# A change to a kernel

A Trainium2 kernel in Tile for eight cores. Each change is traced through the code before it is run; then its result is given, and at the end why.

## The reference

~~~python
import jax, jax.numpy as jnp
from jax import lax
import numpy as np
D_MODEL = 1024
BATCH = 1
SEQ = 1024
DEPTH = 2
CHUNK = 64
Q_BLOCK = 2 * CHUNK
N_MIXERS = 2
CONV_WIDTH = 3
MIX_WIDTH = D_MODEL
SB_HEADS = 16
SB_HEAD_DIM = MIX_WIDTH // SB_HEADS
N_MEM = 256
MEM_HEADS = 4
MEM_HEAD_DIM = 128
MEM_WIDTH = MEM_HEADS * MEM_HEAD_DIM
IN_WIDTH = 3 * MIX_WIDTH + MEM_WIDTH
OUT_WIDTH = MIX_WIDTH + MEM_WIDTH
D_FF = -(-(8 * D_MODEL) // (3 * 256)) * 256
N_CONV_LAYERS = (DEPTH + N_MIXERS - 1) // N_MIXERS
EPS = 1e-6
kernel_name = "hybrid_shortconv_stickbreaking_memxattn"
def rmsnorm(x, g):
    xf = x.astype(jnp.float32)
    y = xf * lax.rsqrt(jnp.mean(xf * xf, axis=-1, keepdims=True) + EPS)
    return (y * g.astype(jnp.float32)).astype(x.dtype)
def short_conv_mixer(b_gate, c_gate, u, w_conv):
    y = c_gate * u
    y = lax.conv_general_dilated(
        y, w_conv[:, None, :].astype(y.dtype),
        window_strides=(1,),
        padding=[(CONV_WIDTH - 1, 0)],
        dimension_numbers=("NWC", "WIO", "NWC"),
        feature_group_count=y.shape[-1])
    return b_gate * y
def stick_breaking_attention(q, k, v):
    b, h, s, dh = q.shape
    n_blk = s // Q_BLOCK
    scale = dh ** -0.5
    kf = k.astype(jnp.float32)
    vf = v.astype(jnp.float32)
    q_blocks = q.astype(jnp.float32).reshape(b, h, n_blk, Q_BLOCK, dh).transpose(2, 0, 1, 3, 4)
    key_pos = jnp.arange(s)
    def block(args):
        qb, t0 = args
        t = t0 + jnp.arange(Q_BLOCK)
        mask = key_pos[None, :] < t[:, None]
        z = jnp.einsum("bhqd,bhkd->bhqk", qb, kf) * scale
        log_keep = jnp.where(mask, jax.nn.log_sigmoid(-z), 0.0)
        later = lax.cumsum(log_keep, axis=3, reverse=True) - log_keep
        log_a = jax.nn.log_sigmoid(z) + later
        a = jnp.where(mask, jnp.exp(log_a), 0.0)
        return jnp.einsum("bhqk,bhkd->bhqd", a, vf)
    out = lax.map(block, (q_blocks, jnp.arange(n_blk) * Q_BLOCK))
    return out.transpose(1, 2, 0, 3, 4).reshape(b, h, s, dh).astype(q.dtype)
def memory_cross_attention(q, mem_kv, g_q, g_k):
    b, s, _ = q.shape
    m = mem_kv.shape[1]
    k, v = jnp.split(mem_kv, 2, axis=-1)
    qh = rmsnorm(q.reshape(b, s, MEM_HEADS, MEM_HEAD_DIM), g_q)
    kh = rmsnorm(k.reshape(b, m, MEM_HEADS, MEM_HEAD_DIM), g_k)
    vh = v.reshape(b, m, MEM_HEADS, MEM_HEAD_DIM)
    scores = jnp.einsum("bshd,bmhd->bhsm", qh, kh).astype(jnp.float32) * (MEM_HEAD_DIM ** -0.5)
    p = jax.nn.softmax(scores, axis=-1).astype(vh.dtype)
    o = jnp.einsum("bhsm,bmhd->bshd", p, vh)
    return o.reshape(b, s, MEM_WIDTH)
def setup_float32(seed: int = 0) -> dict:
    key = jax.random.key(0)
    ks = jax.random.split(key, 13)
    f32 = jnp.float32
    x = jax.random.normal(ks[0], (BATCH, SEQ, D_MODEL), f32)
    mem = jax.random.normal(ks[1], (BATCH, N_MEM, D_MODEL), f32)
    w_in = jax.random.normal(ks[2], (DEPTH, D_MODEL, IN_WIDTH), f32) * D_MODEL ** -0.5
    w_out = jax.random.normal(ks[3], (DEPTH, OUT_WIDTH, D_MODEL), f32) * OUT_WIDTH ** -0.5
    w_mem_kv = jax.random.normal(ks[4], (DEPTH, D_MODEL, 2 * MEM_WIDTH), f32) * D_MODEL ** -0.5
    w_conv = jax.random.normal(ks[5], (N_CONV_LAYERS, CONV_WIDTH, MIX_WIDTH), f32) * CONV_WIDTH ** -0.5
    w_ffn_in = jax.random.normal(ks[6], (DEPTH, D_MODEL, 2 * D_FF), f32) * D_MODEL ** -0.5
    w_ffn_out = jax.random.normal(ks[7], (DEPTH, D_FF, D_MODEL), f32) * D_FF ** -0.5
    g_mix = 1.0 + 0.02 * jax.random.normal(ks[8], (DEPTH, D_MODEL), f32)
    g_mem = 1.0 + 0.02 * jax.random.normal(ks[9], (DEPTH, D_MODEL), f32)
    g_ffn = 1.0 + 0.02 * jax.random.normal(ks[10], (DEPTH, D_MODEL), f32)
    g_q = 1.0 + 0.02 * jax.random.normal(ks[11], (DEPTH, MEM_HEAD_DIM), f32)
    g_k = 1.0 + 0.02 * jax.random.normal(ks[12], (DEPTH, MEM_HEAD_DIM), f32)
    return {"x": x, "mem": mem, "w_in": w_in, "w_out": w_out, "w_mem_kv": w_mem_kv,
            "w_conv": w_conv, "w_ffn_in": w_ffn_in, "w_ffn_out": w_ffn_out,
            "g_mix": g_mix, "g_mem": g_mem, "g_ffn": g_ffn, "g_q": g_q, "g_k": g_k}
def reference_float32(x, mem, w_in, w_out, w_mem_kv, w_conv, w_ffn_in, w_ffn_out,
              g_mix, g_mem, g_ffn, g_q, g_k):
    b, s, _ = x.shape
    for i in range(DEPTH):
        h = rmsnorm(x, g_mix[i])
        proj = h @ w_in[i]
        p0, p1, p2 = jnp.split(proj[..., :3 * MIX_WIDTH], 3, axis=-1)
        q_mem = proj[..., 3 * MIX_WIDTH:]
        if i % N_MIXERS == 0:
            mixed = short_conv_mixer(p0, p1, p2, w_conv[i // N_MIXERS])
        else:
            def heads(t):
                return t.reshape(b, s, SB_HEADS, SB_HEAD_DIM).transpose(0, 2, 1, 3)
            o = stick_breaking_attention(heads(p0), heads(p1), heads(p2))
            mixed = o.transpose(0, 2, 1, 3).reshape(b, s, MIX_WIDTH)
        mem_kv = rmsnorm(mem, g_mem[i]) @ w_mem_kv[i]
        mem_out = memory_cross_attention(q_mem, mem_kv, g_q[i], g_k[i])
        x = x + jnp.concatenate([mixed, mem_out], axis=-1) @ w_out[i]
        h = rmsnorm(x, g_ffn[i])
        gate, up = jnp.split(h @ w_ffn_in[i], 2, axis=-1)
        x = x + (jax.nn.silu(gate) * up) @ w_ffn_out[i]
    return x
_drawn_inputs = setup_float32
def setup_float32(seed=0):
    import zlib
    import numpy as np
    out = dict(_drawn_inputs(seed))
    spreads = {}
    factors = {'g_mem': 8.0, 'g_ffn': 3.366, 'g_q': 8.0, 'g_k': 8.0}
    for name, (base, spread) in spreads.items():
        noise = np.random.default_rng([zlib.crc32(name.encode()), seed]).standard_normal(out[name].shape)
        drawn = base * np.exp(spread * noise) if base else spread * noise
        out[name] = __import__('jax').numpy.asarray(drawn.astype(out[name].dtype))
    for name, factor in factors.items():
        out[name] = (out[name] * factor).astype(out[name].dtype)
    return out
def setup_inputs():
    return {k: jnp.asarray(v).astype(jnp.bfloat16) for k, v in setup_float32(0).items()}
def reference(**inputs):
    out = reference_float32(**{k: v.astype(jnp.float32) for k, v in inputs.items()})
    return jax.tree.map(lambda v: v.astype(jnp.bfloat16), out)
~~~

## The kernel

This version passes the check below. Parts that the changes do not touch are left out, as marked.

~~~python
from concourse import mybir
import concourse.bass as bass
BF = mybir.dt.bfloat16
F32 = mybir.dt.float32
I32 = mybir.dt.int32
AF = mybir.ActivationFunctionType
ALU = mybir.AluOpType
AX = mybir.AxisListType
ALL = ("core_a", "core_b", "hbm")
EPS = 1e-6
NEG = -1e30
def input_shard_spec():
# ... lines 13 to 17 left out
def kernel(tc, ins, outs):
    nc = tc.nc
    x, mem = ins["x"][0], ins["mem"][0]
    out = outs[0][0]
    pid = nc.partition_id()
    par = pid % 2
# ... lines 24 to 26 left out
    dv, ac, pe, gp, sp = nc.vector, nc.scalar, nc.tensor, nc.gpsimd, nc.sync
    with tc.sbuf_pool(name="wts", bufs=1) as wp, \
# ... lines 29 to 31 left out
        def acc(name="acc"):
            return pp.tile([128, 512], F32, name=name, tag="acc", bufs=5)
        def small(shape, dt, name="sm"):
            return pp.tile(shape, dt, name=name, tag="sm", bufs=3)
        xrt = ap.tile([128, 16, 512], BF, name="xrt")
        xr = [xrt[:, 8 * h:8 * h + 8, :] for h in range(2)]
        xv = xrt[:].rearrange("p a b -> p (a b)").rearrange("p (R k f) -> p R k f", R=8, k=8)
        x1 = [ap.tile([128, 8, 512], BF, name=f"x1{h}") for h in range(2)]
        hb = [[ap.tile([128, 8, 512], BF, name=f"hb{h}{t}") for t in range(3)] for h in range(2)]
        mx = [hb[h][0] for h in range(2)]
        mo = [hb[h][1][:].rearrange("p a b -> p (a b)").rearrange("p (t r f) -> p t r f", t=2, r=8) for h in range(2)]
        ssx = ap.tile([128, 8], F32, name="ssx")
        ssr = [[ap.tile([128, 8, 4], F32, name=f"ssr{h}{i}") for i in range(3)] for h in range(2)]
        def flat(t, lo, n):
            return t[:, lo:lo + n, :].rearrange("p a b -> p (a b)")
        identf = ap.tile([128, 128], F32, name="identf")
        ident = ap.tile([128, 128], BF, name="ident")
# ... lines 49 to 51 left out
        onesb = ap.tile([128, 1], BF, name="onesb")
        c128 = ap.tile([128, 1], F32, name="c128")
        for t in (ident, identf):
            dv.memset(t[:], 0.0)
            gp.affine_select(t[:], t[:], pattern=[[-1, 128]], compare_op=ALU.not_equal, fill=1.0, base=0, channel_multiplier=1)
        dv.memset(negm[:], 0.0)
# ... lines 58 to 71 stand in the diff
        nsem = [0]
        def bcast(dst, src, pattern, mode="repeat"):
            s = cc.sems[nsem[0]]
# ... lines 75 to 92 stand in the diff
            raw = wk.tile([128, 8, 256], BF, name="kvraw", tag="kvraw", bufs=1)
            if after is not None:
                gate(raw, after)
            for s in range(2):
                sp.dma_start(
# ... lines 98 to 119 stand in the diff
                gate(t, after)
            sp.dma_start(out=t[:], in_=ins["w_out"][l].rearrange("(k p) n -> p k n", p=128))
            return t
        def load_f1(l, after=None):
            t = wp.tile([128, 8, 768], BF, name="wf1", tag="wf1")
            if after is not None:
                gate(t, after)
            for s in range(2):
                sp.dma_start(out=t[:, :, s * 256:(s + 1) * 256],
                             in_=ins["w_ffn_in"][l][:, bass.ds(pid * 256 + s * 2816, 256)].rearrange("(k p) n -> p k n", p=128))
            for s in range(2):
                sp.dma_start(out=t[:, :, 512 + s * 128:640 + s * 128],
                             in_=ins["w_ffn_in"][l][:, bass.ds(ch2 * 128 + s * 2816, 128)].rearrange("(k p) n -> p k n", p=128))
            return t
        def load_f2(l, after=None):
            t = wp.tile([128, 22, 128], BF, name="wf2", tag="wf2")
            if after is not None:
# ... lines 137 to 169 stand in the diff
            ps = acc("warm")
            for _ in range(n):
                pe.matmul(ps[:], wz[:, 0:128], wz[:], start=True, stop=True)
        warm(7)
# ... lines 174 to 180 stand in the diff
                pe.transpose(tp[:, k, :], memn[:, t, k * 128:(k + 1) * 128], ident[:])
            dv.tensor_copy(memT[:, :, t * 128:(t + 1) * 128], tp[:])
        def fold_tiles():
            return [wk.tile([128, 8, 256], BF, name=n, tag=n, bufs=1) for n in ("kvhi", "kvlo")]
        def fold_lo(l, raw, hi, lo, k):
            dv.scalar_tensor_tensor(lo[:, k, :], in0=raw[:, k, :], scalar=gmemf[:, l, k:k + 1], in1=hi[:, k, :], op0=ALU.mult, op1=ALU.subtract)
        def mem_kv(l, fold):
            vh = ap.tile([128, 2, 128], BF, name=f"vh{l}")
            vl = ap.tile([128, 2, 128], BF, name=f"vl{l}") if l == 0 else None
            khT = ap.tile([128, 256], F32, name=f"khT{l}")
# ... lines 191 to 217 stand in the diff
                dv.tensor_scalar(kn[:], pss[t][:, 0:128], rk[:, t:t + 1], None, op0=ALU.mult)
                kns.append(kn)
            yield
            for t in range(2):
                tp = small([128, 128], F32, "tpk")
                pe.transpose(tp[:], kns[t][:], identf[:])
                dv.tensor_scalar(khT[:, t * 128:(t + 1) * 128], tp[:], gqk[:, l:l + 1], None, op0=ALU.mult)
            yield
        xo = [ap.tile([128, 512], F32, name=f"xo{h}") for h in range(2)]
        xog = [ap.tile([128, 512], F32, name=f"xog{h}") for h in range(2)]
        def split_cols(cols):
            hl = wk.tile([128, 2, 4], BF, name="hl", tag="hl", bufs=2)
            dv.tensor_copy(hl[:, 0, :], cols[:, 0:4])
            dv.tensor_tensor(hl[:, 1, :], cols[:, 0:4], hl[:, 0, :], op=ALU.subtract)
            return hl
        def spread_hl(hl, name):
            ps = small([128, 512], F32, "spr")
            for t in range(4):
                for i in range(2):
                    pe.matmul(ps[:, t * 128:(t + 1) * 128], hl[:, i, t:t + 1].to_broadcast([128, 128]), ident[:],
                              start=i == 0, stop=i == 1)
            b = wk.tile([128, 512], F32, name=name, tag="rb", bufs=3)
            ac.copy(b[:], ps[:])
# ... lines 241 to 259 stand in the diff
            return [xq[:, k, :] for k in range(8)]
        def qproj(ws, xq):
            q = acc("q")
            n = 0
            for w in ws:
                for k in range(8):
# ... lines 266 to 271 stand in the diff
            sq = wk.tile([128, 256], F32, name="sqq", tag="sqq", bufs=1)
# ... lines 273 to 279 stand in the diff
                pe.matmul(mp[:, t:t + 1], sq[:, t * 128:(t + 1) * 128], c128[:], start=True, stop=True)
            s = small([128, 2, 256], F32, "sc")
            for t in range(2):
# ... lines 283 to 290 stand in the diff
            dv.scalar_tensor_tensor(nb[:], in0=mxs[:], scalar=-1.0, in1=rq[:], op0=ALU.mult, op1=ALU.mult)
            p32 = wk.tile([128, 2, 256], F32, name="p32", tag="p32", bufs=1)
            sm = wk.tile([128, 2], F32, name="sm", tag="smx", bufs=2)
            for t in range(2):
                ac.activation(p32[:, t, :], s[:, t, :], AF.Exp, bias=nb[:, t:t + 1], scale=rq[:, t:t + 1], accum_out=sm[:, t:t + 1])
            yield
            rs = wk.tile([128, 2], F32, name="rs", tag="rs", bufs=2)
            dv.reciprocal(rs[:], sm[:])
            pb = wk.tile([128, 2, 256], BF, name="pb", tag="pb", bufs=1)
            for t in range(2):
                dv.tensor_scalar(pb[:, t, :], p32[:, t, :], rs[:, t:t + 1], None, op0=ALU.mult)
            yield
            tp = small([128, 2, 256], BF, "tpp")
            for t in range(2):
                for j in range(2):
                    pe.transpose(tp[:, j, t * 128:(t + 1) * 128], pb[:, t, j * 128:(j + 1) * 128], ident[:])
            pT = wk.tile([128, 2, 256], BF, name="pT", tag="pT", bufs=1)
# ... lines 308 to 329 stand in the diff
                pe.matmul(ps[:], w[:, k, s * 128:(s + 1) * 128], rhs(h, k), start=k == 0, stop=k == 7)
            return ps
        def from_x0(h, k):
            return xv[:, 4 * h:4 * h + 4, k, :]
        def from_xr(h, k):
            return xr[h][:, k, :]
        def from_x1(h, k):
            return x1[h][:, k, :]
        def outproj(l, h, cell):
            ps = cell["ps"] = acc()
# ... lines 340 to 347 left out
        def residual(h, cell, gi, gnext, dst, i):
            ps = cell["ps"]
            snd = wk.tile([128, 512], BF, name="snd", tag="snd", bufs=2)
            dv.scalar_tensor_tensor(snd[:], in0=ps[:], scalar=gf[:, gi:gi + 1], in1=xog[h][:], op0=ALU.mult, op1=ALU.add)
            bcast(dst[h][:], snd[:], "R p f -> S p R f")
            dv.tensor_tensor(xo[h][:], ps[:], xo[h][:], op=ALU.add)
            sq = wk.tile([128, 512], BF, name="sq", tag="sq", bufs=2)
            ac.activation(sq[:], xo[h][:], AF.Square)
            if gnext is not None:
                ac.activation(xog[h][:], xo[h][:], AF.Copy, scale=gf[:, gnext:gnext + 1])
            yield
            mp = small([128, 4], F32, "ssp")
            for t in range(4):
                pe.matmul(mp[:, t:t + 1], sq[:, t * 128:(t + 1) * 128], onesb[:], start=True, stop=True)
            s4 = wk.tile([128, 4], F32, name="s4", tag="s4", bufs=2)
            dv.tensor_copy(s4[:], mp[:])
            bcast(ssr[h][i][:], s4[:], "R p f -> S p R f")
            yield
        rbs = {}
        def ffn_in(l, h, i):
            cols = [(0, 2), (1, 3), (4, 5)]
            for t in range(3):
# ... lines 370 to 375 left out
                g1 = wk.tile([128, 512], F32, name="g1", tag="g1", bufs=2)
# ... lines 377 to 379 left out
                u1 = wk.tile([128, 512], F32, name="u1", tag="u1", bufs=2)
                dv.tensor_tensor(u1[:], u[:], rb[:], op=ALU.mult)
                hh = wk.tile([128, 512], BF, name="hh", tag="hh", bufs=3)
# ... lines 383 to 385 left out
        def ffn_out(l, h, cell, c0=0, c1=512):
            ps = cell["ps"] = acc()
            parts = [(2 * r + t, t, r) for t in range(2) for r in range(8)] + [(16 + r, 2, r) for r in range(6)]
            for n, (c, t, r) in enumerate(parts):
                if n in (8, 16):
                    yield
                pe.matmul(ps[:, 0:c1 - c0], wf2[l][:, c, :], hb[h][t][:, r, c0:c1], start=n == 0, stop=n == 21)
            yield
        def run(g, n=None):
            i = 0
            for _ in g:
                i += 1
                if i == n:
# ... lines 399 to 430 stand in the diff
            pe.transpose(tp[:, k, :], xown[:, k * 128:(k + 1) * 128], ident[:])
        dv.tensor_copy(xs[:, 0:4, :], tp[:, 0:4, :])
# ... lines 433 to 545 stand in the diff
        load_q(1, wq1[:])
        next(g_kv1)
        fa = ffn_in(0, 0, 0)
        next(fa)
        next(rbb)
        run(fa)
        wout.append(load_out(1, after=xo[1][:, 0:1]))
        fb = ffn_in(0, 1, 0)
# ... lines 554 to 560 stand in the diff
        run(fb)
        ob = ffn_out(0, 1, cb)
        qp = wk.tile([128, 2, 512], BF, name="qp", tag="kvhi", bufs=1)
        kTt = wk.tile([128, 2, 512], BF, name="kT", tag="kvlo", bufs=1)
        vvt = wk.tile([128, 2, 8, 128], BF, name="vv", tag="kvraw", bufs=1)
        gp.memset(vvt[:], 0.0)
# ... lines 567 to 569 left out
        def in1(h):
# ... lines 571 to 573 left out
            qs = proj(h, win1, 0, from_xr)
            m, r = recv_stats(h, 1)
            rb = spread(r, f"rb_1{h}")
# ... lines 577 to 595 left out
        def attn(h):
# ... lines 597 to 602 left out
                extra = wk.tile([128, 4, 512], BF, name="extra", tag="extra", bufs=1)
# ... lines 604 to 639 left out
            for n, (a, j) in enumerate(units):
# ... lines 641 to 653 left out
                if n % 2:
                    yield
            for n in (2 * nj - 2, 2 * nj - 1):
                av(n)
            mt = wk.tile([128, 512], BF, name="mt", tag="mt", bufs=2)
            dv.tensor_copy(mt[:], o[:])
            bcast(mx[h][:], mt[:], "R p f -> S p R f")
        next(ob)
        ia = in1(0)
# ... lines 663 to 669 stand in the diff
        run(at0, 2)
        next(ia)
        next(rbb)
        run(at0, 2)
        next(ma)
        next(ma)
# ... lines 676 to 681 left out
        mb, q = next(ib)
        wf1.append(load_f1(1, after=q[0][:, 0:1]))
        at1 = attn(1)
        run(at1, 2)
        next(ib)
        run(at1, 2)
        ca, cb = {}, {}
        oa = outproj(1, 0, ca)
# ... lines 690 to 696 stand in the diff
        run(at1, 2)
        next(mb)
        next(ra)
        run(at1)
# ... lines 701 to 707 stand in the diff
        run(fa)
        fb = ffn_in(1, 1, 2)
        run(fb, 4)
        tp = small([128, 4, 128], F32, "tpxo")
        for t in range(4):
            pe.transpose(tp[:, t, :], xo[1][:, t * 128:(t + 1) * 128], identf[:])
        xot = wk.tile([128, 4, 128], F32, name="xot", tag="rb", bufs=3)
        dv.tensor_copy(xot[:], tp[:])
        def send_out(h, t0, ft, nt):
            fin = flat(xr[h], 2 * t0, 2 * nt)
            bcast(fin.rearrange("p (t r f) -> p t r f", t=nt, r=8), ft[:], "R p t f -> S p t R f")
            r0 = h * 512 + t0 * 128
            sp.dma_start(out=out[r0:r0 + nt * 128, :].rearrange("(t p) f -> p t f", p=128),
                         in_=fin.rearrange("p (t f) -> p t f", t=nt))
        def final_tok(t0, nt):
            ps = [acc() for _ in range(nt)]
# ... lines 724 to 739 left out
        dv.tensor_tensor(xf[:], ca["ps"][:], xo[0][:], op=ALU.add)
        next(fb)
        tp = small([128, 4, 128], BF, "tpf")
# ... lines 743 to 755 left out
~~~

## The check

Each version is built for the chip and then run in the instruction-level simulator with its race detector on. The run must end, and the outputs must be finite and agree with the reference within bounds. A version can fail by a data race, a semaphore race, a deadlock, NaN or inf, wrong values, a read of memory that it has not written, or a refusal by the build. The simulator fills memory that was never written with NaN and refuses most reads of bytes that still belong to an earlier tile. Tile gives a tile its slot at its first write; tiles of one tag take their slots in the order in which the code first writes them, while other ready work may be reordered; a deadlock over slots is found when the kernel is built.

## Change 1, to the kernel above

~~~diff
--- before.py
+++ after.py
@@ -58,14 +58,23 @@
         gp.affine_select(negm[:], negm[:], pattern=[[1, 128]], compare_op=ALU.is_gt, fill=NEG, base=0, channel_multiplier=-1)
         dv.memset(nones[:], -1.0)
         gp.affine_select(ntri[:], nones[:], pattern=[[-1, 128]], compare_op=ALU.is_ge, fill=0.0, base=0, channel_multiplier=1)
-        dv.memset(onesb[:], 1.0)
+        dv.memset(onesb[:], 1.0 / 1024)
+        nhalf = ap.tile([128, 8], F32, name="nhalf")
+        dv.memset(nhalf[:], -0.5)
         dv.memset(c128[:], 1.0 / 128)
-        memx = wk.tile([128, 4, 512], BF, name="memx", tag="extra", bufs=1)
-        memn = flat(memx, 0, 4).rearrange("p (t d) -> p t d", t=2)
-        ac.dma_start(out=memn, in_=mem.rearrange("(t p) d -> p t d", p=128))
+        xown = flat(x1[0], 6, 2)
+        sp.dma_start(out=xown, in_=x[bass.ds(pid * 128, 128), :])
+        grow = ap.tile([34, 128], BF, name="grow")
+        ac.dma_start(out=grow[0:16, :], in_=ins["g_mem"].rearrange("l (k p) -> (l k) p", p=128))
+        ac.dma_start(out=grow[16:24, :], in_=ins["g_mix"][0].rearrange("(k p) -> k p", p=128))
+        ac.dma_start(out=grow[24:26, :], in_=ins["g_ffn"][:, bass.ds(pid * 128, 128)])
+        ac.dma_start(out=grow[26:27, :], in_=ins["g_mix"][1:2, bass.ds(pid * 128, 128)])
+        ac.dma_start(out=grow[27:29, :], in_=ins["g_q"][:, :])
+        ac.dma_start(out=grow[29:31, :], in_=ins["g_k"][:, :])
+        ac.dma_start(out=grow[31:34, :], in_=ins["w_conv"][0])
         shared = [xrt[:]] + [t[:] for t in x1 + hb[0] + hb[1] + ssr[0] + ssr[1] + [ssx]]
         NS = 40
-        msched = tc.manual_schedule(engines={mybir.EngineType.PE, mybir.EngineType.Activation, mybir.EngineType.DVE, mybir.EngineType.SP})
+        msched = tc.manual_schedule(engines={mybir.EngineType.PE, mybir.EngineType.Activation, mybir.EngineType.DVE, mybir.EngineType.SP, mybir.EngineType.Pool})
         msched.__enter__()
         cctx = tc.collective(replica_groups=[list(range(8))], shared_outs=shared, sems=NS)
         cc = cctx.__enter__()
@@ -75,18 +84,6 @@
             nsem[0] += 1
             inc = cc.remote_dma_broadcast_einops(dst, src, remote_sem=s, **{mode: pattern})
             cc.wait_inc(s, inc, acquire=[dst])
-        gmix0 = ap.tile([128, 8], BF, name="gmix0")
-        gmemb = ap.tile([128, 2, 8], BF, name="gmemb")
-        gown = ap.tile([128, 8], BF, name="gown")
-        wcv = ap.tile([128, 3], BF, name="wcv")
-        with nc.allow_non_contiguous_dma(reason="small per-feature vectors"):
-            ac.dma_start(out=gmemb[:], in_=ins["g_mem"].rearrange("l (k p) -> p l k", p=128))
-            ac.dma_start(out=gmix0[:], in_=ins["g_mix"][0].rearrange("(k p) -> p k", p=128))
-            for i, src in enumerate((ins["g_ffn"][0, bass.ds(pid * 128, 128)], ins["g_mix"][1, bass.ds(pid * 128, 128)],
-                                     ins["g_ffn"][1, bass.ds(pid * 128, 128)], ins["g_q"][0], ins["g_k"][0],
-                                     ins["g_q"][1], ins["g_k"][1])):
-                gp.dma_start(out=gown[:, i:i + 1], in_=src.unsqueeze(1))
-            gp.dma_start(out=wcv[:], in_=ins["w_conv"][0].rearrange("t c -> c t"))
         def gate(t, src):
             dv.tensor_copy(t[:, 0, 0:1], src)
         def load_kv(l, after=None):
@@ -98,22 +95,18 @@
                     out=raw[:, :, s * 128:(s + 1) * 128],
                     in_=ins["w_mem_kv"][l][:, bass.ds(head * 128 + s * 512, 128)].rearrange("(k p) n -> p k n", p=128))
             return raw
-        xown = flat(x1[0], 6, 2)
-        sp.dma_start(out=xown, in_=x[bass.ds(pid * 128, 128), :])
-        kvraw0 = load_kv(0)
         def load_q(l, t):
             sp.dma_start(out=t, in_=ins["w_in"][l][:, bass.ds(head * 128 + 3072, 128)].rearrange("(k p) n -> p k n", p=128))
-        wq0r = flat(x1[1], 0, 2).rearrange("p (k n) -> p k n", k=8)
-        load_q(0, wq0r)
+        def load_in_part(l, t, s):
+            sp.dma_start(out=t[:, :, s * 128:(s + 1) * 128],
+                         in_=ins["w_in"][l][:, bass.ds(pid * 128 + s * 1024, 128)].rearrange("(k p) n -> p k n", p=128))
         def load_in(l, after=None):
             t = wp.tile([128, 8, 384], BF, name=f"win{l}")
             if after is not None:
                 gate(t, after)
             for s in range(3):
-                sp.dma_start(out=t[:, :, s * 128:(s + 1) * 128],
-                             in_=ins["w_in"][l][:, bass.ds(pid * 128 + s * 1024, 128)].rearrange("(k p) n -> p k n", p=128))
+                load_in_part(l, t, s)
             return t
-        win0 = load_in(0)
         def load_out(l, after=None):
             t = wp.tile([128, 12, 128], BF, name=f"wout{l}")
             if after is not None:
@@ -137,33 +130,16 @@
                 gate(t, after)
             sp.dma_start(out=t[:], in_=ins["w_ffn_out"][l].rearrange("(k p) n -> p k n", p=128))
             return t
-        wout = [load_out(0)]
-        kvraw1 = load_kv(1)
-        wf1 = [load_f1(0)]
-        wf2 = [load_f2(0)]
-        def rsqrt_ops(t, n, name, steps=3):
-            y = wk.tile([128, 8], F32, name="nw_y", tag="nw_y", bufs=4)
-            a = wk.tile([128, 8], F32, name="nw_a", tag="nw_a", bufs=4)
-            i = wk.tile([128, 8], I32, name="nw_i", tag="nw_i", bufs=4)
+        def rsqrt(t, n, name):
             r = ap.tile([128, n], F32, name=name)
-            ops = [lambda: dv.tensor_scalar(i[:, :n], t.bitcast(I32), 1, None, op0=ALU.logical_shift_right),
-                   lambda: dv.tensor_scalar(y[:, :n].bitcast(I32), i[:, :n], -1.0, float(0x5F3759DF), op0=ALU.mult, op1=ALU.add)]
-            for s in range(steps):
-                dst = r[:, :] if s == steps - 1 else y[:, :n]
-                ops += [lambda: dv.scalar_tensor_tensor(a[:, :n], in0=y[:, :n], scalar=-0.5, in1=y[:, :n], op0=ALU.mult, op1=ALU.mult),
-                        lambda: dv.tensor_tensor(a[:, :n], a[:, :n], t, op=ALU.mult),
-                        lambda dst=dst: dv.scalar_tensor_tensor(dst, in0=a[:, :n], scalar=1.5, in1=y[:, :n], op0=ALU.add, op1=ALU.mult)]
-            return r, ops
+            gp.tensor_tensor(r[:], t, nhalf[:, :n], op=ALU.pow)
+            return r
         def weave(*lists):
             lists = [list(x) for x in lists]
             while any(lists):
                 for x in lists:
                     if x:
                         x.pop(0)()
-        def rsqrt(t, n, name, steps=3):
-            r, ops = rsqrt_ops(t, n, name, steps)
-            weave(ops)
-            return r
         wz = wk.tile([128, 512], BF, name="wz", tag="mt", bufs=2)
         dv.memset(wz[:], 0.0)
         def warm(n):
@@ -174,7 +150,6 @@
         memT = ap.tile([128, 8, 256], BF, name="memT")
         mmean = ap.tile([128, 2], F32, name="mmean")
         kvs = {}
-        fills = {}
         def mem_T(t):
             tp = small([128, 8, 128], BF, "tpm")
             for k in range(8):
@@ -191,27 +166,28 @@
             ks = ap.tile([128, 2], F32, name=f"ks{l}")
             kvs[l] = (khT, vh, vl)
             pss = []
-            mm = [small([128, 256], F32, "kvps") for t in range(2)]
+            mm = [acc("kvps")[:, 0:256] if l else small([128, 256], F32, "kvps")[:] for t in range(2)]
             for i, w in enumerate(fold):
-                for t in range(2):
-                    for k in range(8):
-                        pe.matmul(mm[t][:], memT[:, k, t * 128:(t + 1) * 128], w[:, k, :], start=i == 0 and k == 0, stop=i == 1 and k == 7)
+                for k in range(8):
+                    for t in range(2):
+                        pe.matmul(mm[t], memT[:, k, t * 128:(t + 1) * 128], w[:, k, :], start=i == 0 and k == 0, stop=i == 1 and k == 7)
+                if i == 0:
+                    yield
             yield
             for t in range(2):
                 ps = mm[t]
                 kv = wk.tile([128, 256], F32, name="kvf", tag="kvf", bufs=2)
-                ac.copy(kv[:], ps[:])
+                ac.copy(kv[:], ps)
                 junk = wk.tile([128, 128], F32, name="junk2", tag="junk2", bufs=2)
-                ac.activation(junk[:], kv[:, 0:128], AF.Square, accum_out=ks[:, t:t + 1])
+                ac.activation(junk[:], kv[:, 0:128], AF.Square, scale=128 ** -0.5, accum_out=ks[:, t:t + 1])
                 dv.tensor_scalar(vh[:, t, :], kv[:, 128:256], mrstd[:, t:t + 1], None, op0=ALU.mult)
                 if l == 0:
                     dv.scalar_tensor_tensor(vl[:, t, :], in0=kv[:, 128:256], scalar=mrstd[:, t:t + 1], in1=vh[:, t, :],
                                             op0=ALU.mult, op1=ALU.subtract)
                 pss.append(kv)
             yield
-            dv.scalar_tensor_tensor(ks[:], in0=ks[:], scalar=1.0 / 128, in1=meps[:], op0=ALU.mult, op1=ALU.add)
-            rk, ops = rsqrt_ops(ks[:], 2, f"rk{l}")
-            weave(ops, *fills.pop(("kv", l), []))
+            gp.tensor_tensor(ks[:], ks[:], meps[:], op=ALU.add)
+            rk = rsqrt(ks[:], 2, f"rk{l}")
             kns = []
             for t in range(2):
                 kn = wk.tile([128, 128], F32, name="kn", tag="kn", bufs=2)
@@ -241,19 +217,16 @@
             return b
         def spread(cols, name):
             return spread_hl(split_cols(cols), name)
-        def stats(ss, name):
-            n = 8 if name == "x" else 4
-            m = ap.tile([128, n], F32, name="m_" + name)
-            dv.tensor_scalar(m[:], ss, 1.0 / 1024, EPS, op0=ALU.mult, op1=ALU.add)
-            return m, rsqrt(m[:], n, "r_" + name, steps=2)
         def recv_stats(h, i):
             ss = wk.tile([128, 4], F32, name="ss4", tag="ss4", bufs=2)
             dv.tensor_reduce(ss[:], ssr[h][i][:].rearrange("p r t -> p t r"), axis=AX.X, op=ALU.add)
-            return stats(ss[:], f"{i}{h}")
+            m = ap.tile([128, 4], F32, name=f"m_{i}{h}")
+            gp.tensor_scalar(m[:], ss[:], EPS, None, op0=ALU.add)
+            return m, rsqrt(m[:], 4, f"r_{i}{h}")
         def xq_copy(l, h):
             if l == 0:
-                xq = wk.tile([128, 2, 8, 128], BF, name="xq", tag="xq", bufs=1)
-                dv.tensor_copy(xq[:], xv[:, bass.ds(par * 2 + 4 * h, 2), :, :])
+                xq = flat(hb[h][2], 0, 4).rearrange("p (t k f) -> p t k f", t=2, k=8)
+                gp.tensor_copy(xq, xv[:, bass.ds(par * 2 + 4 * h, 2), :, :])
                 return [xq[:, :, k, :] for k in range(8)]
             xq = wk.tile([128, 8, 256], BF, name="xq", tag="xq", bufs=1)
             dv.tensor_copy(xq[:], xr[h][:, :, bass.ds(par * 256, 256)])
@@ -266,6 +239,11 @@
                     pe.matmul(q[:, 0:256], w[:, k, :], xq[k], start=n == 0, stop=n == 8 * len(ws) - 1)
                     n += 1
             return q
+        def q_evac0(q, qf, sq, h):
+            c = slice(256 * h, 256 * h + 256)
+            ac.copy(qf[:, c], q[:, 0:256])
+            ac.activation(sq[:, c], q[:, 0:256], AF.Square)
+            return qf[:, c], sq[:, c]
         def q_evac(q):
             qf = wk.tile([128, 256], F32, name="qf", tag="qf", bufs=1)
             ac.copy(qf[:], q[:, 0:256])
@@ -273,7 +251,7 @@
             ac.activation(sq[:], q[:, 0:256], AF.Square)
             return qf, sq
         def memattn(l, h, qq, m):
-            khT, vh, vl = kvs[l]
+            khT, vh, _ = kvs[l]
             qf, sq = qq
             mp = small([128, 2], F32, "mp")
             for t in range(2):
@@ -283,8 +261,7 @@
                 pe.matmul(s[:, t, :], qf[:, t * 128:(t + 1) * 128], khT[:], start=True, stop=True)
             tt = wk.tile([128, 2], F32, name="tt", tag="tt", bufs=2)
             dv.scalar_tensor_tensor(tt[:], in0=m[:, bass.ds(par * 2, 2)], scalar=EPS, in1=mp[:], op0=ALU.mult, op1=ALU.add)
-            rq, ops = rsqrt_ops(tt[:], 2, f"rq{l}{h}")
-            weave(ops, *fills.pop(("q", l, h), []))
+            rq = rsqrt(tt[:], 2, f"rq{l}{h}")
             mxs = wk.tile([128, 2], F32, name="mxs", tag="mxs", bufs=2)
             dv.reduce_max(mxs[:], s[:], axis=AX.X)
             nb = wk.tile([128, 2], F32, name="nb", tag="nb", bufs=2)
@@ -308,22 +285,68 @@
             dv.tensor_copy(pT[:], tp[:])
             yield
             o = small([128, 256], F32, "o")
-            vs = [vh, vl] if vl is not None else [vh]
-            n = 0
-            for v in vs:
-                for j in range(2):
-                    pe.matmul(o[:], v[:, j, :], pT[:, j, :], start=n == 0, stop=n == 2 * len(vs) - 1)
-                    n += 1
-            if l == 0:
+            for j in range(2):
+                pe.matmul(o[:], vh[:, j, :], pT[:, j, :], start=j == 0, stop=j == 1)
+            ms = wk.tile([128, 256], BF, name="ms1", tag="ms", bufs=2)
+            ac.copy(ms[:], o[:])
+            bcast(mo[h][:, 0], ms[:], "R p f -> S p R f")
+            yield
+        def memattn0(q, m):
+            khT, vh, vl = kvs[0]
+            mp = small([128, 4], F32, "mp")
+            s = []
+            for h in range(2):
+                qf, sq = q[h]
+                for t in range(2):
+                    pe.matmul(mp[:, 2 * h + t:2 * h + t + 1], sq[:, t * 128:(t + 1) * 128], c128[:], start=True, stop=True)
+            tt = wk.tile([128, 4], F32, name="tt0", tag="tt0", bufs=1)
+            mxs = wk.tile([128, 4], F32, name="mxs0", tag="mxs0", bufs=1)
+            nb = wk.tile([128, 4], F32, name="nb0", tag="nb0", bufs=1)
+            sm = wk.tile([128, 4], F32, name="sm0", tag="sm0", bufs=1)
+            rs = wk.tile([128, 4], F32, name="rs0", tag="rs0", bufs=1)
+            for h in range(2):
+                dv.scalar_tensor_tensor(tt[:, 2 * h:2 * h + 2], in0=m[:, bass.ds(par * 2 + 4 * h, 2)], scalar=EPS,
+                                        in1=mp[:, 2 * h:2 * h + 2], op0=ALU.mult, op1=ALU.add)
+            rq = rsqrt(tt[:], 4, "rq0")
+            for h in range(2):
+                sc = small([128, 2, 256], F32, "sc")
+                s.append(sc)
+                for t in range(2):
+                    pe.matmul(sc[:, t, :], q[h][0][:, t * 128:(t + 1) * 128], khT[:], start=True, stop=True)
+                dv.reduce_max(mxs[:, 2 * h:2 * h + 2], sc[:], axis=AX.X)
+            yield
+            dv.scalar_tensor_tensor(nb[:], in0=mxs[:], scalar=-1.0, in1=rq[:], op0=ALU.mult, op1=ALU.mult)
+            p32 = [wk.tile([128, 2, 256], F32, name="p320", tag="g1", bufs=2) for h in range(2)]
+            for h in range(2):
+                for t in range(2):
+                    c = slice(2 * h + t, 2 * h + t + 1)
+                    ac.activation(p32[h][:, t, :], s[h][:, t, :], AF.Exp, bias=nb[:, c], scale=rq[:, c], accum_out=sm[:, c])
+            yield
+            pb = [wk.tile([128, 2, 256], BF, name="pb0", tag="hh", bufs=3) for h in range(2)]
+            for h in range(2):
+                dv.reciprocal(rs[:, 2 * h:2 * h + 2], sm[:, 2 * h:2 * h + 2])
+                for t in range(2):
+                    dv.tensor_scalar(pb[h][:, t, :], p32[h][:, t, :], rs[:, 2 * h + t:2 * h + t + 1], None, op0=ALU.mult)
+            yield
+            for h in range(2):
+                tp = small([128, 2, 256], BF, "tpp")
+                for t in range(2):
+                    for j in range(2):
+                        pe.transpose(tp[:, j, t * 128:(t + 1) * 128], pb[h][:, t, j * 128:(j + 1) * 128], ident[:])
+                pT = wk.tile([128, 2, 256], BF, name="pT0", tag="snd", bufs=2)
+                dv.tensor_copy(pT[:], tp[:])
+                yield
+                o = small([128, 256], F32, "o")
+                n = 0
+                for v in (vh, vl):
+                    for j in range(2):
+                        pe.matmul(o[:], v[:, j, :], pT[:, j, :], start=n == 0, stop=n == 3)
+                        n += 1
                 ms = wk.tile([128, 2, 256], BF, name="ms0", tag="ms", bufs=2)
                 ac.copy(ms[:, 0, :], o[:])
                 dv.tensor_tensor(ms[:, 1, :], o[:], ms[:, 0, :], op=ALU.subtract)
                 bcast(mo[h], ms[:], "R p t f -> S p t R f")
-            else:
-                ms = wk.tile([128, 256], BF, name="ms1", tag="ms", bufs=2)
-                ac.copy(ms[:], o[:])
-                bcast(mo[h][:, 0], ms[:], "R p f -> S p R f")
-            yield
+                yield
         def proj(h, w, s, rhs):
             ps = acc()
             for k in range(8):
@@ -399,32 +422,9 @@
                     return
         halo = ap.tile([128, 2, 2], F32, name="halo")
         dv.memset(halo[:, 0, :], 0.0)
-        raws = []
-        def conv_a(h, rb, p0, p1):
-            rb2, b, t1 = [flat(x1[h], 2 * i, 2).bitcast(F32) for i in range(3)]
-            ops = [lambda: dv.tensor_tensor(rb2, rb[:], rb[:], op=ALU.mult),
-                   lambda: dv.tensor_tensor(b, p0[:], rb[:], op=ALU.mult),
-                   lambda: dv.tensor_tensor(t1, p1[:], rb2, op=ALU.mult)]
-            return (b, t1, rb2), ops
-        def conv_b(h, bt, p2):
-            b, t1, _ = bt
-            y = wk.tile([128, 514], F32, name="y", tag="y", bufs=1)
-            dv.tensor_copy(y[:, 0:2], halo[:, h, :])
-            dv.tensor_tensor(y[:, 2:514], p2[:], t1, op=ALU.mult)
-            if h == 0:
-                dv.tensor_copy(halo[:, 1, :], y[:, 512:514])
-            c = flat(x1[h], 6, 2).bitcast(F32)
-            ac.activation(c, y[:, 2:514], AF.Copy, scale=wcf[:, 2:3])
-            mt = wk.tile([128, 512], BF, name="mt", tag="mt", bufs=2)
-            def finish():
-                dv.tensor_tensor(mt[:], c, b, op=ALU.mult)
-                bcast(mx[h][:], mt[:], "R p f -> S p R f")
-            def keep():
-                dv.tensor_copy(xo[h][:].rearrange("p (t f) -> p t f", t=4).unsqueeze(2), xv[:, 4 * h:4 * h + 4, bass.ds(pid, 1), :])
-                ac.activation(xog[h][:], xo[h][:], AF.Copy, scale=gf[:, 0:1])
-            return [lambda: dv.scalar_tensor_tensor(c, in0=y[:, 1:513], scalar=wcf[:, 1:2], in1=c, op0=ALU.mult, op1=ALU.add),
-                    lambda: dv.scalar_tensor_tensor(c, in0=y[:, 0:512], scalar=wcf[:, 0:1], in1=c, op0=ALU.mult, op1=ALU.add),
-                    finish, keep]
+        win0 = wp.tile([128, 8, 384], BF, name="win0")
+        for i in range(2):
+            load_in_part(0, win0, i)
         xs = flat(x1[0], 4, 2).rearrange("p (k f) -> p k f", k=8)
         tp = small([128, 8, 128], BF, "tpx")
         for k in range(8):
@@ -433,113 +433,164 @@
         ac.copy(xs[:, 4:8, :], tp[:, 4:8, :])
         for i in range(2):
             bcast(xv[:, :, 4 * i:4 * i + 4, :], xs[:, 4 * i:4 * i + 4, :], "R p k f -> S p R k f")
+        gate(win0[:, :, 256:384], xs[:, 4, 0:1])
+        load_in_part(0, win0, 2)
         sx = wk.tile([128, 1], F32, name="sx", tag="s4", bufs=2)
-        ac.activation(flat(x1[1], 2, 2), xown, AF.Square, accum_out=sx[:])
+        ac.activation(flat(x1[1], 2, 2), xown, AF.Square, scale=1.0 / 32, accum_out=sx[:])
         bcast(ssx[:].unsqueeze(2), sx[:], "R p f -> S p R f")
-        gmemf = ap.tile([128, 2, 8], F32, name="gmemf")
-        dv.tensor_copy(gmemf[:], gmemb[:])
-        gmixf = ap.tile([128, 8], F32, name="gmixf")
-        dv.tensor_copy(gmixf[:], gmix0[:])
+        memx = wk.tile([128, 4, 512], BF, name="memx", tag="extra", bufs=1)
+        memn = flat(memx, 0, 4).rearrange("p (t d) -> p t d", t=2)
+        sp.dma_start(out=memn, in_=mem.rearrange("(t p) d -> p t d", p=128))
+        kvraw0 = load_kv(0)
+        wq0r = flat(x1[1], 0, 2).rearrange("p (k n) -> p k n", k=8)
+        load_q(0, wq0r)
+        wout = [load_out(0)]
+        kvraw1 = load_kv(1)
+        wf1 = [load_f1(0)]
+        wf2 = [load_f2(0)]
+        tp = small([128, 34], BF, "tpg")
+        pe.transpose(tp[:], grow[:], ident[0:34, 0:34])
+        gall = ap.tile([128, 34], F32, name="gall")
+        dv.tensor_copy(gall[:], tp[:])
+        gmemf = gall[:, 0:16].rearrange("p (l k) -> p l k", l=2)
+        gmixf, gf, wcf = gall[:, 16:24], gall[:, 24:27], gall[:, 31:34]
+        warm(10)
+        for k in range(8):
+            dv.tensor_scalar(win0[:, k, 0:256], win0[:, k, 0:256], gmixf[:, k:k + 1], None, op0=ALU.mult)
+        for k in range(8):
+            ac.activation(win0[:, k, 256:384], win0[:, k, 256:384], AF.Copy, scale=gmixf[:, k:k + 1])
+        gqk = ap.tile([128, 2], F32, name="gqk")
+        dv.scalar_tensor_tensor(gqk[:], in0=gall[:, 27:29], scalar=128 ** -0.5, in1=gall[:, 29:31], op0=ALU.mult, op1=ALU.mult)
+        P = {}
+        def pj(h, s, i):
+            if i == 0:
+                P[h, s] = acc()
+            for k in range(4 * i, 4 * i + 4):
+                pe.matmul(P[h, s][:], win0[:, k, s * 128:(s + 1) * 128], from_x0(h, k), start=k == 0, stop=k == 7)
+        for h, i in ((0, 0), (0, 1), (1, 0), (1, 1), (0, 2)):
+            pj(h, i, 0)
+        pj(0, 0, 1)
+        pj(0, 1, 1)
+        pj(0, 2, 1)
+        mall = ap.tile([128, 8], F32, name="m_x")
+        gp.tensor_scalar(mall[:], ssx[:], EPS, None, op0=ALU.add)
+        rall = rsqrt(mall[:], 8, "r_x")
+        xq = [xq_copy(0, h) for h in range(2)]
+        hl = [split_cols(rall[:, 4 * h:4 * h + 4]) for h in range(2)]
+        def spread0(h):
+            ps = small([128, 512], F32, "spr")
+            for t in range(4):
+                for i in range(2):
+                    pe.matmul(ps[:, t * 128:(t + 1) * 128], hl[h][:, i, t:t + 1].to_broadcast([128, 128]), ident[:],
+                              start=i == 0, stop=i == 1)
+            rb2, rb = [flat(x1[h], 2 * i, 2).bitcast(F32) for i in range(2)]
+            ac.copy(rb, ps[:])
+            ac.activation(rb2, ps[:], AF.Square)
+            return rb, rb2
+        conv = {}
+        def conv_a(h, r):
+            rb, rb2 = r
+            b = flat(x1[h], 4, 2).bitcast(F32)
+            t1 = rb2
+            dv.tensor_tensor(t1, P[h, 1][:], rb2, op=ALU.mult)
+            y = wk.tile([128, 514], F32, name="y", tag="y", bufs=1)
+            dv.tensor_copy(y[:, 0:2], halo[:, h, :])
+            dv.tensor_tensor(y[:, 2:514], P[h, 2][:], t1, op=ALU.mult)
+            if h == 0:
+                dv.tensor_copy(halo[:, 1, :], y[:, 512:514])
+            dv.tensor_tensor(b, P[h, 0][:], rb, op=ALU.mult)
+            c = flat(x1[h], 6, 2).bitcast(F32)
+            ac.activation(c, y[:, 2:514], AF.Copy, scale=wcf[:, 2:3])
+            conv[h] = (y, b, c)
+        def conv_b(h):
+            y, b, c = conv[h]
+            dv.scalar_tensor_tensor(c, in0=y[:, 1:513], scalar=wcf[:, 1:2], in1=c, op0=ALU.mult, op1=ALU.add)
+            dv.scalar_tensor_tensor(c, in0=y[:, 0:512], scalar=wcf[:, 0:1], in1=c, op0=ALU.mult, op1=ALU.add)
+            mt = wk.tile([128, 512], BF, name="mt", tag="mt", bufs=2)
+            dv.tensor_tensor(mt[:], c, b, op=ALU.mult)
+            bcast(mx[h][:], mt[:], "R p f -> S p R f")
+        def keep(h):
+            dv.tensor_copy(xo[h][:].rearrange("p (t f) -> p t f", t=4).unsqueeze(2), xv[:, 4 * h:4 * h + 4, bass.ds(pid, 1), :])
+            ac.activation(xog[h][:], xo[h][:], AF.Copy, scale=gf[:, 0:1])
+        r0 = spread0(0)
+        pj(1, 0, 1)
+        pj(1, 1, 1)
         mem_T(0)
         mem_T(1)
-        warm(4)
         hi0, lo0 = fold_tiles()
+        conv_a(0, r0)
+        pj(1, 2, 0)
+        pj(1, 2, 1)
+        r1 = spread0(1)
         for k in range(0, 8, 2):
             ac.activation(hi0[:, k, :], kvraw0[:, k, :], AF.Copy, scale=gmemf[:, 0, k:k + 1])
         for k in range(1, 8, 2):
             dv.tensor_scalar(hi0[:, k, :], kvraw0[:, k, :], gmemf[:, 0, k:k + 1], None, op0=ALU.mult)
+        for k in (1, 3, 5, 7):
+            fold_lo(0, kvraw0, hi0, lo0, k)
+        conv_b(0)
+        for k in (0, 2, 4, 6):
+            fold_lo(0, kvraw0, hi0, lo0, k)
         for t in range(2):
             junk = flat(x1[1], 4 + 2 * t, 2)
-            ac.activation(junk, memn[:, t, :], AF.Square, accum_out=mmean[:, t:t + 1])
+            ac.activation(junk, memn[:, t, :], AF.Square, scale=1.0 / 32, accum_out=mmean[:, t:t + 1])
+        gp.tensor_scalar(mmean[:], mmean[:], EPS, None, op0=ALU.add)
+        mrstd = rsqrt(mmean[:], 2, "mrstd")
+        meps = ap.tile([128, 2], F32, name="meps")
+        gp.tensor_scalar(meps[:], mmean[:], EPS, None, op0=ALU.mult)
         g_kv0 = mem_kv(0, (hi0, lo0))
-        meps = ap.tile([128, 2], F32, name="meps")
-        mrstd, mops = rsqrt_ops(mmean[:], 2, "mrstd")
-        for k in (1, 3, 5, 7):
-            fold_lo(0, kvraw0, hi0, lo0, k)
-        weave([lambda: dv.tensor_scalar(mmean[:], mmean[:], 1.0 / 1024, EPS, op0=ALU.mult, op1=ALU.add)] + mops,
-              [lambda k=k: fold_lo(0, kvraw0, hi0, lo0, k) for k in (0, 2, 4, 6)])
-        dv.tensor_scalar(meps[:], mmean[:], EPS, None, op0=ALU.mult)
+        next(g_kv0)
         next(g_kv0)
         wq0 = [wp.tile([128, 8, 128], BF, name=f"wq0{i}") for i in range(2)]
         for k in range(8):
             g = gmixf[:, k:k + 1]
             ac.activation(wq0[0][:, k, :], wq0r[:, k, :], AF.Copy, scale=g)
             dv.scalar_tensor_tensor(wq0[1][:, k, :], in0=wq0r[:, k, :], scalar=g, in1=wq0[0][:, k, :], op0=ALU.mult, op1=ALU.subtract)
-        xqa = xq_copy(0, 0)
-        q = qproj(wq0, xqa)
-        for k in range(8):
-            g = gmixf[:, k:k + 1]
-            dv.tensor_scalar(win0[:, k, 0:256], win0[:, k, 0:256], g, None, op0=ALU.mult)
-            gp.tensor_scalar(win0[:, k, 256:384], win0[:, k, 256:384], g, None, op0=ALU.mult)
-        gf = ap.tile([128, 8], F32, name="gf")
-        dv.tensor_copy(gf[:, 0:7], gown[:, 0:7])
-        wcf = ap.tile([128, 3], F32, name="wcf")
-        dv.tensor_copy(wcf[:], wcv[:])
-        gqk = ap.tile([128, 2], F32, name="gqk")
-        for l in range(2):
-            dv.scalar_tensor_tensor(gqk[:, l:l + 1], in0=gf[:, 3 + 2 * l:4 + 2 * l], scalar=128 ** -0.5,
-                                    in1=gf[:, 4 + 2 * l:5 + 2 * l], op0=ALU.mult, op1=ALU.mult)
         next(g_kv0)
-        q = q_evac(q)
-        p0 = proj(0, win0, 0, from_x0)
-        p1 = proj(0, win0, 1, from_x0)
-        mall = ap.tile([128, 8], F32, name="m_x")
-        rall, rops = rsqrt_ops(mall[:], 8, "r_x", steps=2)
-        mop = lambda: dv.tensor_scalar(mall[:], ssx[:], 1.0 / 1024, EPS, op0=ALU.mult, op1=ALU.add)
-        fills["kv", 0] = [[mop] + rops]
+        qf = wk.tile([128, 512], F32, name="qf0", tag="u1", bufs=2)
+        sq = wk.tile([128, 512], F32, name="sq0", tag="u1", bufs=2)
+        qs = []
+        q0 = qproj(wq0, xq[0])
+        qs.append(q_evac0(q0, qf, sq, 0))
+        q1 = qproj(wq0, xq[1])
+        conv_a(1, r1)
         next(g_kv0)
-        hl0 = split_cols(rall[:, 0:4])
-        hl1 = split_cols(rall[:, 4:8])
         next(g_kv0)
-        rb0 = spread_hl(hl0, "rb_x0")
-        ma = memattn(0, 0, q, mall[:, 0:4])
-        bt0, ops = conv_a(0, rb0, p0, p1)
-        xqs = []
-        fills["q", 0, 0] = [[lambda: xqs.append(xq_copy(0, 1))] + ops]
+        qs.append(q_evac0(q1, qf, sq, 1))
         hi1, lo1 = fold_tiles()
+        ma = memattn0(qs, mall)
+        next(ma)
+        conv_b(1)
         for k in range(8):
             ac.activation(hi1[:, k, :], kvraw1[:, k, :], AF.Copy, scale=gmemf[:, 1, k:k + 1])
-        next(ma)
-        p2 = proj(0, win0, 2, from_x0)
-        rest = conv_b(0, bt0, p2)
-        q = qproj(wq0, xqs[0])
-        next(ma)
-        weave(rest)
-        q = q_evac(q)
-        p0 = proj(1, win0, 0, from_x0)
-        next(ma)
-        for k in range(0, 4):
-            fold_lo(1, kvraw1, hi1, lo1, k)
-        rb1 = spread_hl(hl1, "rb_x1")
-        next(ma)
-        mb = memattn(0, 1, q, mall[:, 4:8])
-        bt1, ops = conv_a(1, rb1, p0, None)
-        fills["q", 0, 1] = [ops[:2] + [lambda k=k: fold_lo(1, kvraw1, hi1, lo1, k) for k in range(4, 8)]]
-        next(mb)
-        p1 = proj(1, win0, 1, from_x0)
-        next(mb)
-        dv.tensor_tensor(bt1[1], p1[:], bt1[2], op=ALU.mult)
-        p2 = proj(1, win0, 2, from_x0)
-        weave(conv_b(1, bt1, p2))
         ca, cb = {}, {}
         oa, ob = outproj(0, 0, ca), outproj(0, 1, cb)
         next(oa)
-        next(mb)
-        next(mb)
+        next(ma)
+        for h in range(2):
+            keep(h)
+        next(ma)
+        g_kv1 = mem_kv(1, (hi1, lo1))
+        next(g_kv1)
+        next(ma)
+        for k in range(8):
+            fold_lo(1, kvraw1, hi1, lo1, k)
+        next(ma)
+        next(ma)
+        next(ma)
+        next(ob)
+        next(g_kv1)
         msched.__exit__(None, None, None)
         msched = tc.manual_schedule(engines={mybir.EngineType.PE, mybir.EngineType.SP})
         msched.__enter__()
         next(oa)
-        ra = residual(0, ca, 0, 1, x1, 0)
+        ra = residual(0, ca, 0, 2, x1, 0)
         next(ra)
-        g_kv1 = mem_kv(1, (hi1, lo1))
-        next(g_kv1)
         next(g_kv1)
         next(g_kv1)
         next(ra)
         next(ob)
-        next(ob)
-        rbb = residual(1, cb, 0, 1, x1, 0)
+        rbb = residual(1, cb, 0, 2, x1, 0)
         next(rbb)
         win1 = load_in(1, after=xo[1][:, 0:1])
         wq1 = wp.tile([128, 8, 128], BF, name="wq1")
@@ -554,7 +605,7 @@
         run(fb, 3)
         ca, cb = {}, {}
         run(ffn_out(0, 0, ca))
-        ra = residual(0, ca, 1, 2, xr, 1)
+        ra = residual(0, ca, 2, 1, xr, 1)
         next(ra)
         next(fb)
         next(ra)
@@ -663,7 +714,7 @@
         run(ia, 3)
         next(ob)
         next(ob)
-        rbb = residual(1, cb, 1, 2, xr, 1)
+        rbb = residual(1, cb, 2, 1, xr, 1)
         next(rbb)
         ma, _ = next(ia)
         at0 = attn(0)
@@ -690,7 +741,7 @@
         next(oa)
         run(at1, 2)
         next(oa)
-        ra = residual(0, ca, 2, None, x1, 2)
+        ra = residual(0, ca, 1, None, x1, 2)
         next(ra)
         wf2.append(load_f2(1, after=xo[0][:, 0:1]))
         next(mb)
@@ -701,7 +752,7 @@
         fa = ffn_in(1, 0, 2)
         run(fa, 3)
         run(outproj(1, 1, cb))
-        rbb = residual(1, cb, 2, None, x1, 2)
+        rbb = residual(1, cb, 1, None, x1, 2)
         next(rbb)
         next(fa)
         next(rbb)
~~~

### Trace

1. Hunks in order.
 - Constants: `onesb` becomes 1/1024; `nhalf` [128,8] is new. `memx` moves later. `xown` (x1[0] rows 6..7) loads early. `grow` [34,128] takes the gain vectors by row. Pool joins the manual schedule.
 - The old gain tiles and their DMAs go. `load_in` is split into `load_in_part`. Loads of `kvraw0`, `wq0r`, `win0`, `wout`, `kvraw1`, `wf1`, `wf2` move later.
 - `rsqrt` becomes one Pool `pow`.
 - `mem_kv`: layer 1 uses tag acc; the square carries its scale; one more yield.
 - `recv_stats`, `xq_copy`: the layer 0 copy goes to Pool and `hb[h][2]` rows 0..3.
 - `q_evac0`; `memattn0` for both halves (tags g1, hh, snd, ms, u1).
 - Main body: `win0` folds, `pj` accumulators, `spread0`, `conv_a`, `conv_b`, `keep` on x1[h] rows 0..7; new order of generators.
 - Gain indices 1 and 2 swap in the `residual` calls.

2. Gains. `grow` rows are 0..15 g_mem, 16..23 g_mix[0], 24..25 g_ffn, 26 g_mix[1], 27..28 g_q, 29..30 g_k, 31..33 w_conv. The six DMAs cover all 34 rows before `pe.transpose(tp[:], grow[:], ident[0:34, 0:34])`. `gf` = columns 24..26, so 0 is ffn0, 1 is ffn1, 2 is mix1. The calls `residual(0, ca, 0, 2, ...)`, `(2, 1)` and `(1, None)` follow ffn0→mix1→ffn1. Consistent.

3. Means. Is 1/1024 applied exactly once? `sx` uses `scale=1.0 / 32` inside Square, giving x²/1024; `ssp` multiplies by `onesb` = 1/1024, a power of two exact in bf16; `recv_stats` and `mall` then add only EPS. `ks` uses 128^-0.5 squared and adds `meps`. Each is applied once in printed lines.

4. Pow on Pool. Operands `mall`, `ks`, `tt`, `mmean`, `ss` and `nhalf` are all SBUF tiles, so the rule that GpSimd has no PSUM access is kept. `ssx` is SBUF as well. The `xq` copy on Pool is SBUF to SBUF. The Trainium skill does not say whether Pool accepts `pow`; nothing printed contradicts it.

5. acc slots (5). The warm tiles have no reader and free after their matmuls. The `pj` loop opens P00, P01, P10, P11, P02: five live. The sixth, P12, opens at `pj(1, 2, 0)`, placed after `conv_a(0, r0)`, whose three DVE operations are the last readers of P01, P02, P00. `conv_a(0)` needs `r0`, whose spread matmuls come before on PE. P12 takes one freed slot, q0 and q1 the other two. `conv_a(1, r1)` frees P10, P11, P12 before `oa`, g_kv1's two and `ob` (four). No cycle.

6. sm slots (3). Gains, tpx, spr and tpm are each evacuated promptly; kvps takes two, then tpk; `memattn0` takes mp and two sc, with mp released by the `tt` lines and sc by the Exp lines, which precede the tpp transposes. This closes too.

7. kvraw, bufs=1: `load_kv(1)` waits on SP for the folds of `kvraw0`. Do those folds need anything later on SP? `kvraw0`, `memn` and `wq0r` are issued earlier on SP, and the folds read `kvraw0`, `gmemf` and `hi0` only. The wait ends. wf1 and wf2 merely come later.

8. win0: parts 0 and 1 load whole, then `gate(win0[:, :, 256:384], xs[:, 4, 0:1])` writes one column, then part 2's DMA overwrites it. All 384 columns are written before scaling.

9. x1[0] rows. `xown` 6..7, `xs` 4..5. `spread0(0)` takes rb2 = rows 0..1 and rb = rows 2..3; b overwrites 4..5 after the `xs` broadcasts have been issued, a write-after-read that Tile tracks; c overwrites 6..7 after `xown`'s readers. t1 = rb2 is elementwise in place. Nothing live is lost in half 0.

10. x1[1] rows. `wq0r = flat(x1[1], 0, 2)...` puts the raw layer 0 query weights in rows 0..1, loaded by `load_q(0, wq0r)`. The Square junk for `sx` is rows 2..3; memory junk is rows 4..7. Question: does `spread0(1)` meet `wq0r` while it is still needed? `rb2, rb = [flat(x1[h], 2 * i, 2).bitcast(F32) for i in range(2)]` with h=1, i=0 gives rb2 = x1[1] rows 0..1: 1024 bf16, 2048 bytes per partition, exactly `wq0r`'s bytes.

11. Order. `r1 = spread0(1)` stands before the hi0 folds, and executes `ac.activation(rb2, ps[:], AF.Square)`. The readers of `wq0r` stand after two `next(g_kv0)`: `ac.activation(wq0[0][:, k, :], wq0r[:, k, :], ...)` and the `scalar_tensor_tensor` for `wq0[1]`. In program order: DMA write, rb2 write, then weight read. In the version before, `conv_a(1, ...)`, which wrote those rows, came after `wq0` was formed. Tile tracks the three accesses on the same tile, so it orders them as written; there is no race and no unwritten read, and the weights are lost on every schedule. `conv_a(1, r1)`, which consumes rb2 itself, is later and unaffected.

12. What the readers get. rb2 holds 512 fp32 squares of the row rsqrt, near 1, the same on every partition. Read as bf16, element 2j is the low half of value j and element 2j+1 the high half. High halves are near 1. Low halves are the lower 16 mantissa bits of an fp32 square, so effectively arbitrary patterns with an arbitrary exponent field: of 512 low halves about two have exponent 0xFF (NaN or inf), and roughly a quarter exceed 2^64 in magnitude.

13. Propagation. `wq0[0]` carries these through the gain; `wq0[1]` is raw·g minus it, and inf minus inf is NaN. Columns k*128+n with n even are low halves, so half the query features are garbage. `qproj` sums them; `q_evac0` squares q in fp32, and anything past about 2^64 overflows to inf. `mp` goes inf, `rq` = pow gives 0 or NaN, and `nb = -mxs*rq` multiplies a huge or infinite maximum by it. Exp, `sm` and `rs` carry NaN into `ms` and `mo`, and so into x.

14. Remaining places. `qf0` and `sq0` fill both u1 slots, `p320` both g1 slots, `pb0` two of three hh slots, all of matching byte size. `xq` in `hb[h][2]` rows 0..3 is read by `qproj` well before ffn broadcasts. Lines that use `onesb` outside the print cannot be judged.

15. Weighing. The one fault found is certain on every schedule: rb2 of half 1 overwrites the raw query weights before they are folded. Because fp32 bits are reinterpreted as bf16 weights, overflow and NaN are expected at once in layer 0's memory attention rather than merely finite error. The forecast is NaN or inf, with finite wrong values the less likely form.

Verdict before the run: it produces NaN or inf (chance of passing: 4 in 100).

### Result

The version produced NaN or inf.

~~~text
concourse.bass_interp.WorkerFailure: Worker process crashed during simulation: 1 (exit code 1), 2 (exit code 1), 3 (exit code 1), 4 (exit code 1), 5 (exit code 1), 6 (exit code 1), 7 (exit code 1), 8 (exit code 1)
Worker 1 raised bass_rust.NonfiniteError: unnamed has 80 nonfinite elements, 0.244140625%
(The other workers' errors are in this exception's `raised`, and on stderr.)
~~~

## Trying a fix

Steps 10 and 11 found it. The 80 nonfinite elements at 0.244140625% imply 32768 elements, 128 by 256: likely a `q` product, some tokens overflowing under the huge weights of step 12. The read of `wq0r` must precede `spread0(1)`; moving the `wq0` fold needs no space.

~~~diff
--- before.py
+++ after.py
@@ -522,4 +522,9 @@
         pj(1, 2, 0)
         pj(1, 2, 1)
+        wq0 = [wp.tile([128, 8, 128], BF, name=f"wq0{i}") for i in range(2)]
+        for k in range(8):
+            g = gmixf[:, k:k + 1]
+            ac.activation(wq0[0][:, k, :], wq0r[:, k, :], AF.Copy, scale=g)
+            dv.scalar_tensor_tensor(wq0[1][:, k, :], in0=wq0r[:, k, :], scalar=g, in1=wq0[0][:, k, :], op0=ALU.mult, op1=ALU.subtract)
         r1 = spread0(1)
         for k in range(0, 8, 2):
@@ -542,9 +547,4 @@
         next(g_kv0)
         next(g_kv0)
-        wq0 = [wp.tile([128, 8, 128], BF, name=f"wq0{i}") for i in range(2)]
-        for k in range(8):
-            g = gmixf[:, k:k + 1]
-            ac.activation(wq0[0][:, k, :], wq0r[:, k, :], AF.Copy, scale=g)
-            dv.scalar_tensor_tensor(wq0[1][:, k, :], in0=wq0r[:, k, :], scalar=g, in1=wq0[0][:, k, :], op0=ALU.mult, op1=ALU.subtract)
         next(g_kv0)
         qf = wk.tile([128, 512], F32, name="qf0", tag="u1", bufs=2)
~~~

The fold now reads the loaded weights before `rb2` of half 1 takes rows 0..1, and `wq0` has its own tiles, so later writes cannot reach it. Its only inputs are `gmixf` and the `load_q` issued on SP before `load_kv(1)`, so the slot wait of `kvraw1` closes no cycle. Tile counts and space stay the same. The remaining risk is a second fault hidden by the first, in a left-out line or in the new Pool work. Chance of passing: 87 in 100.

The patched version passed the check.

The run confirms that folding the weights first cures the fault; the patched version was not run on a chip. It does not confirm the reading of the 80 elements. "must precede" holds only while `wq0r` and `rb2` share rows; `r1 = spread0(1)` could also move after the fold. The patch also changes what waits: on ScalarE the half 1 copy into `rb` now stands behind the load of `wq0r`.

## Why change 1 failed

The rule comes from the code: storage reused in program order loses its old contents, and Tile enforces that order. Before the change `wq0r` had the same rows, but both folds of `wq0` were formed before `conv_a(1, ...)` wrote them.

On a chip the query weights would be lost as well, since the printed order itself overwrites them; not run.

The trace in hindsight. The forecast was right. Steps 10 and 11 decided it, and both hold.

Step 2 is false in its count: "The six DMAs cover all 34 rows"; seven `ac.dma_start` lines fill `grow`, and the coverage holds.

Step 12's expected "about two" NaN or inf patterns is an estimate from uniform bits, and the message does not bear it out: `rb2` is equal on all partitions, so a nonfinite weight would show in multiples of 128, and 80 is none. Step 13 foresaw overflow in the square; the count points rather to `q` itself, likely. Its "half the query features are garbage" counts too few: the odd columns hold values near 1 in place of their weights, so every feature is wrong.

Step 4's doubt about `pow` on Pool is settled for the check by the patched version, which keeps it and passed. Step 14 left the unseen uses of `onesb` open; that pass settles them too, for the check.

To carry over. When a reordering moves the first write of a scratch view ahead, compare its byte range with every other view of the same tile. Where they overlap, the last readers of what the other view still holds must come before the write.
